# A change to a kernel

A Trainium2 kernel in raw Bass. Each change is traced through the code before it is run; then its result is given, and at the end why.

## The inputs

From the reference program:

~~~python
D_MODEL = 2048
BATCH = 1
SEQ = 256
DEPTH = 1
DEC_BATCH = 8
DEC_SEQ = 4
PAST_LEN = 2048
PAGE_SIZE = 128
D_MIX = D_MODEL
D_ATTN = D_MIX // 2
D_SSM = D_MIX - D_ATTN
HEAD_DIM = 64
N_HEADS = D_ATTN // HEAD_DIM
N_KV_HEADS = N_HEADS // 4
REP = N_HEADS // N_KV_HEADS
D_KV = N_KV_HEADS * HEAD_DIM
ROT_DIM = HEAD_DIM // 4
ROPE_THETA = 500000.0
WINDOW = 128
Q_BLOCK = 128
SSM_CH = 16
N_SSM_GROUPS = D_SSM // SSM_CH
SSM_STATE = 64
PROJ_COLS = D_ATTN + 2 * D_KV + D_SSM
N_EXPERT_GROUPS = 4
EXPERTS_PER_GROUP = 8
N_EXPERTS = N_EXPERT_GROUPS * EXPERTS_PER_GROUP
D_EXPERT = D_MODEL // 4
TOP_K_IN_GROUP = 2
DEEPNORM_ALPHA = (2.0 * DEPTH) ** 0.25
DEEPNORM_BETA = (8.0 * DEPTH) ** -0.25
LN_EPS = 1e-5
kernel_name = 'hymba_s5_swa_sink_hiermoe_deepnorm_adaln_step'
~~~

The reference program's inputs, by name, type and shape:

~~~text
x_prompt: float32 [1, 256, 2048]
x_sample: float32 [8, 4, 2048]
cache_k_win: float32 [1, 8, 128, 4, 64]
cache_v_win: float32 [1, 8, 128, 4, 64]
state_ssm_re: float32 [1, 8, 64, 64]
state_ssm_im: float32 [1, 8, 64, 64]
c_prompt: float32 [1, 2048]
c_sample: float32 [8, 2048]
ada_w: float32 [1, 2048, 12288]
ada_b: float32 [1, 12288]
w_in: float32 [1, 2048, 2560]
attn_sinks: float32 [1, 16]
ssm_lambda_re: float32 [1, 64, 64]
ssm_lambda_im: float32 [1, 64, 64]
ssm_log_step: float32 [1, 64]
ssm_b_re: float32 [1, 64, 64, 16]
ssm_b_im: float32 [1, 64, 64, 16]
ssm_c_re: float32 [1, 64, 16, 64]
ssm_c_im: float32 [1, 64, 16, 64]
ssm_d: float32 [1, 1024]
ssm_glu_w: float32 [1, 1024, 1024]
ssm_glu_b: float32 [1, 1024]
attn_norm_g: float32 [1, 1024]
ssm_norm_g: float32 [1, 1024]
w_out: float32 [1, 2048, 2048]
ln1_g: float32 [1, 2048]
ln1_b: float32 [1, 2048]
router_group_w: float32 [1, 2048, 4]
router_group_b: float32 [1, 4]
router_expert_w: float32 [1, 2048, 32]
router_expert_b: float32 [1, 32]
exp_w_gate: float32 [1, 32, 2048, 512]
exp_w_up: float32 [1, 32, 2048, 512]
exp_w_down: float32 [1, 32, 512, 2048]
ln2_g: float32 [1, 2048]
ln2_b: float32 [1, 2048]
~~~

## The kernel

This version passes the check below. Parts that the changes do not touch are left out, as marked.

~~~python
from contextlib import ExitStack
import numpy as np
import concourse.bass as bass
from concourse import mybir
F32 = mybir.dt.float32
I32 = mybir.dt.int32
ALU = mybir.AluOpType
ACT = mybir.ActivationFunctionType
AX = mybir.AxisListType
P = 128
D = 2048
KD = D // P
# ... lines 13 to 22 left out
E, EPG, NEG, FE = 32, 8, 4, 512
SLOTS = 64
XB = 2 * T // (SLOTS + 1)
NBLK = E + XB
# ... lines 27 to 45 left out
C_ID, C_ONE, C_IOTA, C_ROT, C_SEL, C_N = 0, 128, 256, 320, 368, 528
R_LT, R_E, R_Q, R_ONE, R_SH, R_K, R_J = 0, 128, 160, 161, 162, 163, 171
R_P = R_J + NBLK
# ... lines 49 to 54 left out
I_LIVE, I_N = I_FIRST + E, I_FIRST + E + 1
# ... lines 56 to 161 left out
def build(nc, a, o, scratch):
# ... lines 163 to 172 left out
    with ExitStack() as ctx:
# ... lines 174 to 176 left out
        X = sb("X", [P, 3, D])
        H = sb("H", [P, 3, D])
        MT = sb("MT", [P, KD, T])
# ... lines 180 to 188 left out
        slot_i = sb("slot_i", [P, 3, 2], I32)
# ... lines 190 to 199 left out
        bank = ctx.enter_context(nc.psum_tensor("bank", [P, 8, 512], F32))
        ident = con[:, C_ID:C_ID + P]
# ... lines 202 to 231 left out
        def S(name):
            name = SHARED[name][0] if name in SHARED else name
            if name not in sems:
                sems[name] = ctx.enter_context(nc.semaphore(name))
            return sems[name]
# ... lines 237 to 305 left out
        def load_expert_chunk(sp, e, j, live=None):
# ... lines 307 to 312 left out
            sp.dma_start(ring[:, slot_of[j], :], src.rearrange("o p n -> (o p) n"),
                         cond=live).then_inc(landed[slot_of[j]], 16)
# ... lines 315 to 345 left out
        GX = [later[:, at:at + 512] for at in (4608, 5120, 5632, 9216)]
        GXs = later[:, 9728:10240]
        Ps = Hf[:, 0:1280].rearrange("p (b w) -> p b w", b=NB)
        PTc = Hf[:, 1280:2304].rearrange("p (b r) -> p b r", b=NB)
        PTn = Xf[0:NS, 4608:5632].rearrange("p (b r) -> p b r", b=NB)
        tmp = BCf[:, 0:1024].rearrange("p (i n) -> p i n", i=2)
        SP = BCf[:, 1024:1536]
        rs_row = Hf[0:1, 2704:2704 + SEQ + P]
        sq_out = BCf[:, 1536:1792]
        sum4 = BCf[:, 1792:1792 + NS]
        OS = BCf[:, 3584:4096].rearrange("p (b d) -> p b d", b=NB)
        att = qkv[:, :, 0:DA]
        UNITS = [(n, g) for n in range(2) for g in range(NKV)]
        X_BANK, Y_BANK = 3, 7
        S_BANKS = [[i % 2] for i in range(4)] + [[0, 1]] * 4
        OUT_BANKS = [(4, 5, 6)] * 4 + [(0, 1, 6), (4, 5, 7)] * 2
        TURNS_KT, TURNS_KC, TURNS_HS, TURNS_Q0, TURNS_Q1, TURNS = 0, 3, 7, 12, 15, 18
        L = later
        g_q, b_q = L[:, 8704:9216], L[:, 8192:8704]
        dot, sq_junk, w_s = L[:, 6144:7168].rearrange("p (i n) -> p i n", i=2), L[:, 10752:11264], L[:, 11264:11776]
        R4 = BCf[:, 2048:2560]
        R4T = BCf[:, 1824:1888].rearrange("p (k r) -> p k r", k=KD)
        RW4 = BCf[0:4, 1888:1924]
        rw = BCf[:, 2560:2560 + 576].rearrange("p (k e) -> p k e", k=KD)
        rwg = BCf[:, 3136:3200].rearrange("p (k e) -> p k e", k=KD)
        rwe = BCf[:, 3200:3712].rearrange("p (k e) -> p k e", k=KD)
        rbias = BCf[:, 3712:3748]
        rc = BCf[:, 3748:3748 + R_LTS]
        Q4 = BCf[:, 3968:4096]
        LTS = MODf[:, 32:160]
        RT = Hf[:, 4608:4608 + 960].rearrange("p (i b e) -> p i b e", i=10, b=3)
        SC = Hf[:, 5568:5824].rearrange("p (b q r) -> p b q r", b=2, q=4)
        SCT = Hf[:, 5824:6080].rearrange("p (b t) -> p b t", b=2)
        zero72 = Hf[0:1, 5824:5896]
        SUM = Hf[:, 6080:6128].rearrange("p (b i q) -> p b i q", b=2, i=6)
        sm = Hf[:, 6128:6144]
        Ss, Shs = Xf[:, 4608:5120], Xf[:, 5120:5632]
        LG = Xf[:, 5632:5740].rearrange("p (b e) -> p b e", b=3)
        RK = Xf[:, 5740:5868].rearrange("p (b e) -> p b e", b=4)
        rsm = Xf[:, 5868:5964].rearrange("p (i b c) -> p i b c", i=8, b=3)
        xt = Xf[:, 5964:6092].rearrange("p (i e) -> p i e", i=4)
        xf = Xf[:, 6092:6092 + NBLK]
        xk = Hf[:, 4704:4704 + 160].rearrange("p (e k) -> p e k", k=5)
        kc = MODf[:, 0:16]
        stf = st[:, :, :].rearrange("p b c -> p (b c)")
        E6 = stf[:, 0:12].rearrange("p (b i) -> p b i", b=2)
        rho = stf[:, 28:30]
        ssum = stf[:, 80:84]
        xs, hs_q = X[:, 2, 0:512], H[:, 2, 0:512]
        MTf = MT[:, :, :].rearrange("p k t -> p (k t)")
        zT = MTf[:, 2304:3328].rearrange("p (b k t) -> p b k t", b=2, k=4)
        hT = MTf[:, 3328:3840].rearrange("p (q k t) -> p q k t", q=4, k=4)
# ... lines 398 to 403 stand in the diff
        LAST_BANK = 7
        def mt_nth(i):
            return 6 if i == "samples" else i + 1 if i < 5 else i + 2
        def mt_count(i):
            return 10 if i == "samples" else 2 * i + (8 if i >= 5 else 0)
        def out_done(q):
            return first[("out", q % 4, 3 if q < 4 else 1)] + 1
        def turn_bank(t):
            return 3 + t % 2 if t < TURNS_Q1 else t % 2
        XG = MODf[:, 0:1024].rearrange("p (i n) -> p i n", i=2)
        xT = BCf[:, 0:1024].rearrange("p (i k s) -> p i k s", i=2, k=4)
        SG = BCf[:, 1024:1536]
        AC = BCf[:, 1536:2048]
        aT = BCf[:, 2048:2304].rearrange("p (j s) -> p j s", j=4)
        sel = MODf[:, 1280:1472].rearrange("p (b s) -> p b s", b=3)
        YS = BCf[:, 2560:3584].rearrange("p (j n) -> p j n", j=2)
        hi = slice(64, 128)
        row_edge = MODf[:, 1024:1024 + 2 * E]
        edge_sign, edge_past = MODf[:, 1088:1088 + 2 * E], MODf[:, 1152:1152 + 2 * E]
        row_at, row_valid = MODf[:, 1216:1217], MODf[:, 1217:1218]
        def y_cols(q):
            at = q % 2 * 2 + q // 2
            return slice(512 * at, 512 * at + 512)
        def expert_loops(eng, body, start=0):
            with eng.Fori(start, start + FULL - 1) as it:
                body(it)
            extra = eng.value_load(rint[0:1, I_EXTRA:I_EXTRA + 1], min_val=0, max_val=NBLK - FULL)
            with eng.Fori(start + FULL - 1, start + NBLK - 1) as it:
                with eng.If(extra > it - (start + FULL - 1)):
                    body(it)
                    eng.nop()
                eng.nop()
            eng.nop()
            return extra
        g2_q, b2_q = X[:, 2, 512:1024], X[:, 2, 1024:1536]
        def moe_pool(pool):
            n = first[("out", 3, 1)]
            pool.wait_ge(landed[n % PRE_RING], 16 * (n // PRE_RING + 1))
            for r in range(0, NBLK * SLOTS, P):
                pool.dma_start(y_dram[r:r + P, :].rearrange("p (i n) -> p i n", i=4), spread_mid(con[:, 0:512], 4))\
                    .then_inc(S("y_written"), 16)
            def body(e):
                pool.wait_ge(S("rint_ready"), since("rint_ready") + 4)
                pool.wait_ge(S("y_row"), e)
                pool.indirect_dma_start(y_dram.rearrange("r (c n) -> (r c) n", c=2),
                                        bass.IndirectOffsetOnAxis(ap=y_row[:, :], axis=0),
                                        YS[:, :, :].rearrange("p j n -> p (j n)"), None,
                                        bounds_check=2 * NBLK * SLOTS - 1, oob_is_err=False)\
                    .then_inc(S("y_written"), 16)
# ... lines 453 to 455 left out
        def moe_sp(sp):
            sp.wait_ge(S("rint_ready"), since("rint_ready") + 4)
            live = sp.value_load(rint[0:1, I_LIVE:I_LIVE + 1], min_val=1, max_val=E)
            with sp.Fori(1, E) as e:
                first = sp.value_load(rint[0:1, bass.ds(e + I_FIRST, 1)], min_val=1, max_val=NBLK - 1)
                expert = sp.value_load(rint[0:1, bass.ds(e + I_LIST, 1)], min_val=0, max_val=E - 1)
                for j in range(RING):
                    sp.wait_ge(used, len(plan) + (first - 1) * RING + j + 1)
                    load_expert_chunk(sp, expert, j, live > e)
            tail_sp(sp)
        def moe_dve(dve, rows_done, go, count, xe, end_of, first_of, behind, both, product, lg, gm, m1, m2):
# ... lines 467 to 505 left out
                dve.wait_ge(S("ys_act"), e + 2)
                V.tensor_copy(y_row[:, :], row_valid).then_inc(S("y_row"), 1)
            dve.nop().then_inc(S("ys_dve"), 1)
            select(0)
            for i in range(2, 8):
                rows_done(i)
            some, wide, number = xk[:, :, 0], xk[:, :, 1], rc[:, R_E:R_E + E]
            key, key_at, to_first, first, end, named = (RT[:, i, j, :] for i, j in
                                                        ((3, 0), (3, 1), (3, 2), (8, 0), (8, 1), (8, 2)))
            own, spare = RT[0:E, 5, 0:2, :], RT[0:E, 5, 2, :]
            go(V.memset(xk[:, 0, 1:2], 0.0))
            go(V.tensor_tensor_scan(key_at, ones[:, 0:E], wide, 0.0, ALU.mult, ALU.add))
            go(V.scalar_tensor_tensor(out=key_at, in0=key_at, scalar=WIDE_STEP, in1=number, op0=ALU.mult, op1=ALU.subtract))
            go(V.scalar_tensor_tensor(out=key_at, in0=key_at, scalar=WIDE_FROM, in1=wide, op0=ALU.add, op1=ALU.mult))
            go(V.tensor_tensor(key, key_at, number, ALU.add), V.tensor_tensor(named, some, number, ALU.mult))
            go(V.scalar_tensor_tensor(out=spare, in0=ident[0:E, 0:E], scalar=1.0, in1=key[0:E, :],
                                      op0=ALU.mult, op1=ALU.mult, accum_out=xf[0:E, 3:4]))
            go(*[V.scalar_tensor_tensor(out=RT[0:E, 4, i, :], in0=key[0:E, :], scalar=xf[0:E, 3:4], in1=n[0:E, :],
                                        op0=ALU.is_lt, op1=ALU.mult, accum_out=xf[0:E, 4 + i:5 + i])
                 for i, n in enumerate((xe, some))])
            V.tensor_tensor(own, spread_mid(ident[0:E, 0:E], 2), spread(xf[0:E, 4:6], E), ALU.mult)\
             .then_inc(S("own_ready"), 1)
            dve.wait_ge(S("order_ps"), 1)
            go(V.tensor_copy(first, bank[:, 3, ORDER_AT:ORDER_AT + E]))
            go(V.tensor_tensor(to_first, first, first_of, ALU.subtract), V.tensor_tensor(end, first, xe, ALU.add),
               V.tensor_scalar(row_edge[:, 0:E], first, 2.0 * SLOTS, float(NO_ROW), ALU.mult, ALU.add))
            go(V.scalar_tensor_tensor(out=row_edge[:, E:], in0=count, scalar=2.0, in1=row_edge[:, 0:E],
                                      op0=ALU.mult, op1=ALU.add))
            rows_out(0)
            at, place = rc[0:NBLK, R_P:R_P + 1], bank[0:NBLK, 3, ORDER_AT + E:ORDER_AT + 2 * E]
            for i, (upto, op, part) in enumerate(((end[0:NBLK, :], ALU.is_le, some), (place, ALU.is_equal, named),
                                                  (place, ALU.is_lt, xe))):
                dve_chain.tick(V.scalar_tensor_tensor(out=RT[0:NBLK, 4, i, :], in0=upto, scalar=at, in1=part[0:NBLK, :],
                                                      op0=op, op1=ALU.mult, accum_out=xf[0:NBLK, i:i + 1]))
            go(V.tensor_scalar(behind[0:1, 0:1], end_of[0:1, E - 1:E], float(FULL), None, ALU.subtract),
               V.tensor_reduce(behind[0:1, 1:2].unsqueeze(2), some[0:1, :].unsqueeze(1), AX.X, ALU.add))
            V.nop().then_inc(S("xf_ready"), 1)
            turned_out(0)
            dve.wait_ge(S("xf_ps"), since("xf_ps") + 1)
            V.tensor_copy(rint[0:1, I_EXTRA:I_EXTRA + 1], behind[0:1, 0:1]).then_inc(S("rint_ready"), 1)
            V.tensor_copy(rint[0:1, I_LIVE:I_N], behind[0:1, 1:2]).then_inc(S("rint_ready"), 1)
            V.tensor_scalar(rint[0:1, I_PLACE:I_FIRST], bank[0:1, 3, 0:2 * NBLK], E - 1.0, None, ALU.min)\
             .then_inc(S("rint_ready"), 1)
            V.tensor_copy(rint[0:1, I_FIRST:I_LIVE], bank[0:1, 3, 2 * NBLK:2 * NBLK + E]).then_inc(S("rint_ready"), 1)
            go(V.tensor_tensor(product, both, to_first.unsqueeze(1).unsqueeze(1).to_broadcast([P, 2, 3, E]), ALU.mult))
            moved = rsm[:, 7, :, 0:2]
            go(V.tensor_reduce(moved.rearrange("p b i -> p i b").unsqueeze(3), product, AX.X, ALU.add))
            go(V.scalar_tensor_tensor(out=slot_f[:, :, :], in0=moved, scalar=float(SLOTS), in1=slot_f[:, :, :],
                                      op0=ALU.mult, op1=ALU.add))
            go(V.tensor_scalar(rsm[:, 6, 0, 0:2], slot_f[:, 2, :], 4.0, rc[:, R_Q:R_Q + 1], ALU.mult, ALU.add),
# ... lines 556 to 562 stand in the diff
            V.tensor_tensor(rsm[:, 1, :, :], lg, gm.to_broadcast([P, 3, NEG]), ALU.subtract).then_inc(S("lg_sub"), 1)
            V.tensor_tensor(m2, m2, m1, ALU.subtract).then_inc(S("lg_sub"), 1)
            dve.wait_ge(S("lg_exp"), 2)
            gv = rsm[:, 4, :, 0:1]
            go(V.tensor_reduce(gv, rsm[:, 1, :, :], AX.X, ALU.add))
            go(V.reciprocal(gv, gv), V.tensor_scalar(rsm[:, 5, :, 0:1], m2, 1.0, None, ALU.add))
            go(V.reciprocal(rsm[:, 5, :, 0:1], rsm[:, 5, :, 0:1]))
            go(V.tensor_tensor(cwt[:, :, 0:1], gv, rsm[:, 5, :, 0:1], ALU.mult))
            go(V.tensor_tensor(cwt[:, :, 1:2], cwt[:, :, 0:1], m2, ALU.mult))
            dve_chain.settle(dve)
            for b in range(2):
                x = X[:, b, :]
                dve_chain.tick(V.scalar_tensor_tensor(out=x, in0=x, scalar=E6[:, b, 0:1], in1=GE[:, 0, :],
                                                      op0=ALU.subtract, op1=ALU.mult))
                dve_chain.settle(dve)
                V.scalar_tensor_tensor(out=x, in0=x, scalar=stf[:, 24 + b:25 + b], in1=GE[:, 1, :],
                                       op0=ALU.mult, op1=ALU.add).then_inc(S("x1_ready"), 1)
            dve.wait_ge(S("rint_ready"), since("rint_ready") + 4)
            last = expert_loops(dve, body) + FULL - 1
            at, live = rsm[:, 0, :, 0:2], rsm[:, 1, :, 0:2]
# ... lines 583 to 588 stand in the diff
                go(*[V.tensor_scalar(w[i], iota, at[:, b, i:i + 1], cwt[:, b, i:i + 1], ALU.is_equal, ALU.mult)
# ... lines 590 to 598 stand in the diff
            dve.wait_ge(used, last * RING + len(plan) + RING)
            V.tensor_copy(YS[:, 1, :], bank[:, 5, :]).then_inc(S("dw_ready"), 1)
            tail_dve(dve)
        def moe_act(act):
            def rows_out(it):
                act.wait_ge(S("ga_ps"), it + 1)
                nc.scalar.copy(XG[:, 0, :], bank[:, 0, :]).then_inc(S("rows_ready"), 1)
            def turned_out(it):
                act.wait_ge(S("turn_ps"), it + 1)
                nc.scalar.copy(xT[:, 0, :, :], bank[:, 0, :].rearrange("p (k s) -> p k s", k=4)).then_inc(S("xg_ready"), 1)
            def body(e):
                rows_out(e + 1)
                act.wait_ge(used, len(plan) + e * RING + 8)
                nc.scalar.activation(SG[hi, :], bank[0:64, 2, :], ACT.Silu).then_inc(S("sg_ready"), 1)
                act.wait_ge(S("at_ps"), e + 1)
                nc.scalar.copy(aT, bank[:, 3, 0:256].rearrange("p (j s) -> p j s", j=4)).then_inc(S("at_ready"), 1)
                turned_out(e + 1)
                act.wait_ge(used, len(plan) + (e + 1) * RING)
                act.wait_ge(S("y_written"), Y_FILLED + 16 * e)
                nc.scalar.copy(YS[:, 0, :], bank[:, 4, :]).then_inc(S("ys_act"), 1)
            act.nop().then_inc(S("ys_act"), 1)
            rows_out(0)
            turned_out(0)
            act.wait_ge(S("lg_sub"), 1)
            nc.scalar.activation(rsm[:, 1, :, :], rsm[:, 1, :, :], ACT.Exp).then_inc(S("lg_exp"), 1)
            act.wait_ge(S("lg_sub"), 2)
            nc.scalar.activation(rsm[:, 3, :, 0:1], rsm[:, 3, :, 0:1], ACT.Exp).then_inc(S("lg_exp"), 1)
            act.wait_ge(S("rint_ready"), since("rint_ready") + 4)
            last = expert_loops(act, body) + FULL - 1
            for i in range(5):
                act.wait_ge(S("g2_ps"), i + 1)
                dst = G2[:, 512 * i:512 * i + 512] if i < 4 else G2s
                nc.scalar.copy(dst, bank[:, G2_BANKS[i], :]).then_inc(S("g2_ready"), 1)
            act.wait_ge(S("g2_ps"), 6)
            nc.scalar.copy(SWT.rearrange("p b t -> p (b t)"), bank[:, 0, 0:3 * P]).then_inc(S("g2_ready"), 1)
            act.wait_ge(used, last * RING + len(plan) + 8)
            nc.scalar.activation(SG[hi, :], bank[0:64, 2, :], ACT.Silu).then_inc(S("sg_ready"), 1)
            act.wait_ge(S("at_ps"), last + 1)
            nc.scalar.copy(aT, bank[:, 3, 0:256].rearrange("p (j s) -> p j s", j=4)).then_inc(S("at_ready"), 1)
            act.wait_ge(S("y_written"), 16 * last + Y_FILLED)
            act.nop()
            act.wait_ge(used, last * RING + len(plan) + 9)
            act.nop().then_inc(S("y_all"), 1)
            act.wait_ge(used, last * RING + len(plan) + RING)
            nc.scalar.copy(YS[:, 0, :], bank[:, 4, :]).then_inc(S("g2_ready"), 1)
            nc.scalar.activation(srms[:, 0:1], rms[:, 0:1], ACT.Sqrt)
            tail_act(act)
        def moe_pe(pe):
            def gather_first(it):
                pe.wait_ge(S("sel_ready"), it + 1)
# ... lines 649 to 653 left out
                pe.matmul(bank[:, 3, ORDER_AT:ORDER_AT + 2 * E], ones[0:E, :],
                          RT[0:E, 5, 0:2, :].rearrange("p i e -> p (i e)"), start=True, stop=True)\
                  .then_inc(S("order_ps"), 1)
                gather_samples()
            def gather_rows(i, b):
                for h in range(2):
                    q = 2 * i + h
                    pe.matmul(bank[64 * h:64 * h + 64, i, :], sel[:, b, :], H[:, b, 512 * q:512 * q + 512],
                              start=(b == 0), stop=False)
            def gather_samples():
                for q in range(4):
                    r = slice(32 * q, 32 * q + 32)
                    mm = pe.matmul(bank[64 * (q % 2):64 * (q % 2) + 64, q // 2, :], sel[r, 2, :], H[r, 2, 0:512],
                                   start=False, stop=True)
                mm.then_inc(S("ga_ps"), 1)
            def turn(it):
                pe.wait_ge(S("rows_ready"), 2 * it + 2)
                for i in range(2):
                    for k in range(4):
                        mm = pe.transpose(bank[:, i, P * k:P * k + P], XG[:, i, k:512:4], ident)
                mm.then_inc(S("turn_ps"), 1)
            def next_rows(e, k):
                if k == 4:
                    pe.wait_ge(S("sel_ready"), e + 2)
                    gather_rows(0, 0)
                    gather_rows(0, 1)
                elif k == 8:
                    gather_rows(1, 0)
                    gather_rows(1, 1)
                elif k == 12:
                    gather_samples()
            def gate2(x):
                r = slice(32 * x, 32 * x + 32)
                pe.matmul(bank[:, G2_BANKS[x], :], con[r, C_SEL:C_SEL + P], MOD[r, 3, :], start=True, stop=True)\
                  .then_inc(S("g2_ps"), 1)
            def last_weights(k):
                if k == 4:
                    pe.wait_ge(S("mod_ready"), 5)
                    gate2(0)
                    gate2(1)
                elif k == 8:
                    gate2(2)
                    gate2(3)
                elif k == 12:
                    pe.wait_ge(S("g2_ready"), 2)
                    for g in range(4):
                        r = slice(32 * g, 32 * g + 32)
                        mm = pe.matmul(bank[r, G2_BANKS[4], :], con[r, C_SEL + P:C_SEL + P + NS], MOD[r, 3, :],
                                       start=True, stop=True)
# ... lines 703 to 709 stand in the diff
                for k in range(KD):
                    between(k)
                    for i in range(2):
                        j = 2 * (k // 4) + i
                        at = slot_of[j]
                        if k % 4 == 0:
                            pe.wait_ge(landed[at], 16 * (last_slot_uses[at] + 1) + 16 * place)
                        q = k // 4
                        mm = pe.matmul(bank[64 * i:64 * i + 64, 2, :], xT[:, q // 2, k % 4, 64 * (q % 2):64 * (q % 2) + 64],
                                       ring[:, at, 512 * (k % 4):512 * (k % 4) + 512], start=(k == 0), stop=(k == KD - 1))
                        if k % 4 == 3:
                            mm.then_inc(used, 1)
            def down(e, place):
                pe.wait_ge(S("rint_ready"), since("rint_ready") + 4)
                pe.wait_ge(S("act_ready"), e + 1)
                for j in range(4):
                    mm = pe.transpose(bank[:, 3, SLOTS * j:SLOTS * j + SLOTS], AC[hi, j:FE:4], ident[hi, 64:128])
                mm.then_inc(S("at_ps"), 1)
                pe.wait_ge(S("at_ready"), e + 1)
                pe.wait_ge(S("ys_act"), e + 1)
                pe.wait_ge(S("ys_dve"), e + 1)
                for j in range(4):
                    at = slot_of[8 + j]
                    pe.wait_ge(landed[at], 16 * (last_slot_uses[at] + 1) + 16 * place)
                    for c in range(4):
                        mm = pe.matmul(bank[64 * (c % 2):64 * (c % 2) + 64, 4 + c // 2, :], aT[:, j, :],
                                       ring[:, at, 512 * c:512 * c + 512], start=(j == 0), stop=(j == 3))
                    mm.then_inc(used, 1)
            def place_of(e):
                return pe.value_load(rint[0:1, bass.ds(e + I_PLACE, 1)], min_val=0, max_val=E - 1)
            def body(e):
                place = place_of(e)
                gate_up(e, place, lambda k: next_rows(e, k))
                turn(e + 1)
                down(e, place)
            gather_first(0)
            turn(0)
            pe.wait_ge(S("xf_ready"), since("xf_ready") + 1)
            for i in range(3):
                mm = pe.matmul(bank[0:1, 3, NBLK * i:NBLK * i + NBLK], xf[0:NBLK, i:i + 1], ident[0:NBLK, 0:NBLK],
                               start=True, stop=True)
            mm.then_inc(S("xf_ps"), 1)
            pe.wait_ge(S("rint_ready"), since("rint_ready") + 4)
            last = expert_loops(pe, body) + FULL - 1
            place = place_of(last)
            gate_up(last, place, last_weights)
            down(last, place)
            tail_pe(pe)
        Y = ring[:, 6:10, :].rearrange("p (b i) d -> p b i d", i=2)
        Yq, xq, mq = [ring[:, 10, 512 * i:512 * i + 512] for i in range(2)], X[:, 2, 0:512], st[:, 2, :]
        SW, SW2, SWT = (MTf[:, 3328:3712].rearrange("p (b t) -> p b t", b=3), MTf[:, 3712:3840],
                        MTf[:, 3968:4352].rearrange("p (b t) -> p b t", b=3))
        G2_BANKS = (0, 1, 6, 7, 1)
        F_ORDER = [2, 0, 1]
        Y_BANKS = {2: [7], 0: [0, 1, 2, 3], 1: [4, 5, 6, 7]}
        Y_FROM = {2: 0, 0: 1, 1: 5}
        S2 = stf[:, 32:48].rearrange("p (b i q) -> p b i q", b=2, i=2)
        M2 = stf[:, 48:60].rearrange("p (b i) -> p b i", b=2)
# ... lines 768 to 773 stand in the diff
                                            bass.IndirectOffsetOnAxis(ap=slot_i[:, b, i:i + 1], axis=0))\
                        .then_inc(S(f"y_in{b}"), 16)
            pool.wait_ge(S("x1_ready"), 2)
            pool.dma_start(GE[:, 0, :], a["ln2_g"].to_broadcast([P, D])).then_inc(S("ln2_in"), 16)
            pool.dma_start(GE[:, 1, :], a["ln2_b"].to_broadcast([P, D])).then_inc(S("ln2_in"), 16)
            for x, t in (("ln2_g", g2_q), ("ln2_b", b2_q)):
                for q in range(4):
                    pool.dma_start(t[32 * q:32 * q + 32, :], a[x][:, 512 * q:512 * q + 512].to_broadcast([32, 512]))\
                        .then_inc(S("ln2_in"), 16)
        def tail_sp(sp):
            sp.wait_ge(S("smp_out"), 1)
            for q in range(4):
                sp.dma_start(o["y_sample"].rearrange("b t d -> (b t) d")[:, 512 * q:512 * q + 512],
                             xq[32 * q:32 * q + 32, :]).then_inc(S("out_done"), 16)
            for b in range(2):
                for h in range(2):
                    c = slice(h * D // 2, (h + 1) * D // 2)
                    sp.wait_ge(S("x_out"), 2 * b + h + 1)
                    sp.dma_start(o["y_prompt"][0, P * b:P * b + P, c], X[:, b, c]).then_inc(S("out_done"), 16)
            for j in range(RING):
                sp.wait_ge(landed[j], 16 * (last_slot_uses[j] + E))
# ... lines 795 to 819 stand in the diff
                    pe.matmul(bank[:, 7, 0:2], Q4, mq[:, 16:18], start=True, stop=True).then_inc(S("smp_mom"), 1)
        def tail_act(act):
            act.wait_ge(S("x_sum"), 1)
            nc.scalar.activation(Yq[1], xq, ACT.Square, accum_out=mq[:, 17:18]).then_inc(S("x_sq"), 1)
            for b in range(2):
                for q in range(4):
                    c = slice(512 * q, 512 * q + 512)
                    act.wait_ge(S("x_sum"), 2 + 4 * b + q)
                    nc.scalar.activation(Y[:, b, 1, y_cols(q)], X[:, b, c], ACT.Square, accum_out=S2[:, b, 1, q:q + 1])\
                      .then_inc(S("x_sq"), 1)
                if b == 0:
                    act.wait_ge(S("ln_var"), LN_DONE["ln2"] + 1)
                    nc.scalar.activation(mq[:, 27:28], mq[:, 26:27], ACT.Sqrt).then_inc(S("ln_std"), 1)
            for b in range(2):
                act.wait_ge(S("ln_var"), LN_DONE["ln2"] + 2 + b)
                nc.scalar.activation(M2[:, b, 4:5], M2[:, b, 3:4], ACT.Sqrt).then_inc(S("ln_std"), 1)
        def tail_dve(dve):
            V = nc.vector
            def go(i):
                dve_chain.tick(i)
                dve_chain.settle(dve)
            def add(n, y, at, gain, x, total):
                dve.wait_ge(S("y_ps"), n)
                go(V.tensor_tensor(y, bank[:, at, :], gain, ALU.mult))
                V.scalar_tensor_tensor(out=x, in0=x, scalar=ALPHA, in1=y, op0=ALU.mult, op1=ALU.add, accum_out=total)\
                 .then_inc(S("x_sum"), 1)
            def sums(b):
                for q in range(4):
                    c = slice(512 * q, 512 * q + 512)
                    add(Y_FROM[b] + q + 1, Y[:, b, 0, y_cols(q)], Y_BANKS[b][q], G2[:, c], X[:, b, c], S2[:, b, 0, q:q + 1])
            def moments(b):
                m = M2[:, b, :]
                dve.wait_ge(S("x_sq"), 5 + 4 * b)
                go(V.tensor_reduce(m[:, 0:2].unsqueeze(2), S2[:, b, :, :], AX.X, ALU.add))
                go(V.tensor_scalar(m[:, 0:2], m[:, 0:2], 1.0 / D, None, ALU.mult))
                go(V.tensor_tensor(m[:, 2:3], m[:, 0:1], m[:, 0:1], ALU.mult))
                V.scalar_tensor_tensor(out=m[:, 3:4], in0=m[:, 1:2], scalar=EPS, in1=m[:, 2:3],
                                       op0=ALU.add, op1=ALU.subtract).then_inc(S("ln_var"), 1)
            def norm(b):
                m = M2[:, b, :]
                dve.wait_ge(S("ln_std"), LN_DONE["ln2"] + 2 + b)
                go(V.reciprocal(m[:, 5:6], m[:, 4:5]))
                for h in range(2):
                    c = slice(h * D // 2, (h + 1) * D // 2)
                    x = X[:, b, c]
                    go(V.scalar_tensor_tensor(out=x, in0=x, scalar=m[:, 0:1], in1=GE[:, 0, c], op0=ALU.subtract, op1=ALU.mult))
                    V.scalar_tensor_tensor(out=x, in0=x, scalar=m[:, 5:6], in1=GE[:, 1, c], op0=ALU.mult, op1=ALU.add)\
                     .then_inc(S("x_out"), 1)
            dve.wait_ge(S("g2_ready"), 5)
            add(1, Yq[0], 7, G2s, xq, mq[:, 16:17])
# ... lines 870 to 887 left out
        with nc.Block() as block:
# ... lines 889 to 914 left out
            def _(pool):
# ... lines 916 to 969 left out
                for i, s in ((0, "k"), (1, "v")):
                    cache = (KC, VC)[i]
                    new = slice(DA + DKV * i, DA + DKV * i + DKV)
# ... lines 973 to 1025 left out
            def _(act):
# ... lines 1027 to 1085 left out
                for half in range(2):
                    act.wait_ge(used, first[("qkv", 3 + half, 3)] + 1)
                    for m in (4 * half, 4 * half + 1):
                        u_out(nc.scalar.copy, m, "u_act")
                    if half == 0:
# ... lines 1091 to 1198 left out
                def exps(i):
                    n = UNITS[i][0]
                    w = slice(0, 2 * P) if n else slice(P, 2 * P)
# ... lines 1202 to 1249 left out
                def squares(q, blocks=(0, 1)):
                    c = q - 4
                    for b in blocks:
                        cols = slice(512 * c, 512 * c + 512)
# ... lines 1254 to 1308 left out
            def _(dve):
# ... lines 1310 to 1315 left out
                dve_chain.tick(V.tensor_tensor(sum9, ident[:, 0:32], ident[:, 32:64], ALU.add))
                for g in range(2, 4):
                    dve_chain.settle(dve)
                    dve_chain.tick(V.tensor_tensor(sum9, sum9, ident[:, 32 * g:32 * g + 32], ALU.add))
# ... lines 1320 to 1413 left out
                def ab_part(i, k):
# ... lines 1415 to 1421 left out
                    for h in range(2):
                        r, c = slice(64 * h, 64 * h + 64), slice(16 * h, 16 * h + 16)
# ... lines 1424 to 1427 left out
                def h_quarter(j):
                    ks = slice(4 * j, 4 * j + 4)
# ... lines 1430 to 1455 left out
                def go(*ins):
                    for i in ins:
                        dve_chain.tick(i)
                    dve_chain.settle(dve)
# ... lines 1460 to 1477 left out
                while n < NPC:
                    pc, ps = spread(c[:, :, n - 1], n), spread(s[:, :, n - 1], n)
                    lo, hi = slice(0, n), slice(n, 2 * n)
# ... lines 1481 to 1500 left out
                for half in range(2):
                    dve.wait_ge(used, first[("qkv", 3 + half, 3)] + 1)
                    for m in (4 * half + 2, 4 * half + 3):
                        u_out(V.tensor_copy, m, "u_ready")
                def states(m):
                    q4 = slice(4 * m, 4 * m + 4)
# ... lines 1507 to 1601 left out
                for j in range(3):
                    nb = min(3, NB - 3 * j)
                    src = bank[:, j, 0:160 * nb].rearrange("p (b w) -> p b w", b=nb)
                    bs = slice(3 * j, 3 * j + nb)
# ... lines 1606 to 1623 left out
                go(V.tensor_tensor(sum4, ident[:, 0:32], ident[:, 32:64], ALU.add))
                go(V.tensor_tensor(sum4, sum4, ident[:, 64:96], ALU.add))
                V.tensor_tensor(sum4, sum4, ident[:, 96:128], ALU.add).then_inc(S("sum4_ready"), 1)
# ... lines 1627 to 1634 left out
                def samples_attended():
                    dve.wait_ge(S("so_ps"), 1)
                    for g in range(NKV):
                        r = slice(32 * g, 32 * g + 32)
                        src = bank[r, 0:4, :].rearrange("p j (b n) -> p (j b) n", b=2)[:, :, HD * g:HD * g + HD]
                        V.tensor_tensor(OS[r, :, :], src, spread(sden[r, :], HD), ALU.mult).then_inc(S("so_ready"), 1)
                def head(i):
                    n, g = UNITS[i]
                    w = slice(0, 2 * P) if n else slice(P, 2 * P)
# ... lines 1644 to 1677 left out
                def blocks_out(q):
                    cols = slice(512 * q, 512 * q + 512)
# ... lines 1680 to 1684 left out
                def samples_out(q):
                    r = slice(32 * (q % 4), 32 * (q % 4) + 32)
# ... lines 1687 to 1757 left out
                def last_block(q, b, between=None):
                    c = q - 4
                    cols = slice(512 * c, 512 * c + 512)
# ... lines 1761 to 1784 left out
                def moments(at, n, x):
                    dve.wait_ge(S("smp_ps"), since("smp_ps") + n)
                    go(V.tensor_scalar(sm[:, at:at + 2], bank[:, 6, x:x + 2], 1.0 / D, None, ALU.mult))
                    go(V.tensor_tensor(sm[:, at + 2:at + 3], sm[:, at:at + 1], sm[:, at:at + 1], ALU.mult))
                    V.scalar_tensor_tensor(out=sm[:, at + 3:at + 4], in0=sm[:, at + 1:at + 2], scalar=EPS,
                                           in1=sm[:, at + 2:at + 3], op0=ALU.add, op1=ALU.subtract).then_inc(S("ms_ready"), 1)
# ... lines 1791 to 1851 left out
                def first_max(l, m, eq, key):
# ... lines 1853 to 1856 left out
                    go(V.tensor_reduce(rsm[:, 7, :, 0:1], eq, AX.X, ALU.max))
                    go(V.tensor_tensor(eq, eq, rsm[:, 7, :, 0:1].to_broadcast([P, 3, n]), ALU.is_equal))
                lg, le = LG[:, :, 0:NEG], LG[:, :, NEG:]
                gm, goh = rsm[:, 0, :, 0:1], RT[:, 0, :, 0:NEG]
# ... lines 1861 to 1868 left out
                m1, m2, o1, o2 = rsm[:, 2, :, 0:1], rsm[:, 3, :, 0:1], RT[:, 3, :, 0:EPG], RT[:, 4, :, 0:EPG]
# ... lines 1870 to 1903 left out
            def _(pe):
                pe.wait_ge(S("con_in"), 16)
                pe.wait_ge(S("silu_c"), 1)
                for k in range(KD):
                    mm = pe.transpose(bank[:, 7, NROW * k:NROW * k + NROW], crow[:, k:D:KD], ident[0:NROW, 0:NROW])
# ... lines 1909 to 1928 left out
                def u_part(half, j):
                    pe.wait_ge(S("ht_ready"), 5 * j + 5)
                    w = arrived(pe, first[("qkv", 3 + half, j)]).rearrange("p (k n) -> p k n", k=4)
                    for m in range(4):
                        for k in range(4):
                            mm = pe.matmul(bank[:, 4 * half + m, 0:T], w[:, k, P * m:P * m + P], MT[:, 4 * j + k, :],
                                           start=(j == 0 and k == 0), stop=(j == 3 and k == 3))
                    mm.then_inc(used, 1)
                def b_turned(i):
# ... lines 1938 to 1940 left out
                    for q in range(4):
                        mm = pe.transpose(bank[:, 6, P * q:P * q + P], ABr[:, c, 4 * m + q, :, :].rearrange("p r n -> p (r n)"), ident)
# ... lines 1943 to 1946 left out
                pe.transpose(bank[:, 7, 224:256], vrow, ident[0:32, 0:32])
                for k in range(4):
                    pe.transpose(bank[:, 7, 256 + 8 * k:264 + 8 * k], abrow[:, k:512:4], ident[0:8, 0:8])
                pe.wait_ge(S("cw_ready"), 1)
                for i in range(7):
                    mm = pe.transpose(bank[:, 7, NP * i:NP * i + NP], cw[:, i, :], ident[0:NP, 0:NP])
                mm.then_inc(S("co_ps"), 1)
                for i in range(12):
# ... lines 1955 to 1958 left out
                    for k in range(4):
                        d = 512 * (i % 4) + k
                        mm = pe.transpose(bank[:, i % 4, n * k:n * k + n], X[0:n, b, d:d + 509:4], ident[0:n, 0:n])
# ... lines 1962 to 1965 left out
                for c in range(2):
                    for j in range(2):
                        mm = pe.transpose(bank[:, 6, 256 * c + P * j:256 * c + P * j + P], srow[:, j, c, :], ident)
# ... lines 1969 to 1972 left out
                for i in range(4):
                    for m in range(4):
                        mm = pe.transpose(bank[:, i, P * m:P * m + P], Cw[:, i // 2, 4 * (i % 2) + m, :], ident)
# ... lines 1976 to 2015 left out
                def taps(h):
# ... lines 2017 to 2019 left out
                    for m in range(4):
                        for k in range(2):
                            for c in range(2):
                                for q in range(4):
                                    p = 16 * h + 4 * m + q
                                    g = slice(32 * q, 32 * q + 32)
# ... lines 2026 to 2030 left out
                def ssm_out(m):
# ... lines 2032 to 2035 left out
                    for k in range(QC):
                        for q in range(4):
                            g = slice(32 * q, 32 * q + 32)
# ... lines 2039 to 2049 left out
                def turn(t, n, tiles):
                    if t >= 2:
                        pe.wait_ge(S("turned"), t - 1)
                    for x, src in enumerate(tiles):
                        m = src.shape[1]
                        mm = pe.transpose(bank[0:m, turn_bank(t), n * x:n * x + n], src, ident[0:n, 0:n])
# ... lines 2056 to 2111 left out
                def by_quarters(b, v, at):
                    for g in range(4):
                        r = slice(32 * g, 32 * g + 32)
                        mm = pe.matmul(bank[r, b, :], con[r, C_SEL + at:C_SEL + at + NS], MOD[r, v, :], start=True, stop=True)
# ... lines 2116 to 2137 left out
                for b in range(NB):
                    for g in range(NKV):
                        h = slice(64 * (g % 2), 64 * (g % 2) + 64)
# ... lines 2141 to 2149 left out
                for i in range(4):
                    w = slice(0, WIN) if i < 2 else slice(WIN, 160)
                    for b in range(4):
                        src = Ps[:, 4 * (i % 2) + b, w]
                        mm = pe.transpose(bank[0:src.shape[1], i, P * b:P * b + P], src, ident)
                    mm.then_inc(S("spt_ps"), 1)
                def scores(i):
                    n, g = UNITS[i]
                    h = slice(64 * (g % 2), 64 * (g % 2) + 64)
# ... lines 2159 to 2168 left out
                def project(q, half, between=None):
                    k0 = 4 * half + (8 if q < 4 else 0)
                    b0, b1, b2 = OUT_BANKS[q]
                    w = arrived(pe, first[("out", q % 4, k0 // 4)]).rearrange("p (m n) -> p m n", m=4)
                    for k in range(4):
                        for b, x in ((0, b0), (1, b1)):
                            pe.matmul(bank[:, x, :], MT[:, k0 + k, P * b:P * b + P], w[:, k, :],
                                      start=(half == 0 and k == 0), stop=(half == 1 and k == 3))
                        if between:
                            between(k)
                    if half == 0 and 0 < q < 4:
                        pe.wait_ge(S("x_smp"), q)
                    for k in range(4):
                        mm = pe.matmul(bank[32 * k:32 * k + 32, b2, :], MT[:, k0 + k, SEQ:T], w[:, k, :],
                                       start=(half == 0), stop=(half == 1))
                    mm.then_inc(used, 1)
                def sum_parts(q):
                    r = slice(32 * (q % 4), 32 * (q % 4) + 32)
                    pe.wait_ge(S("parts_ready"), q + 1)
                    pe.matmul(bank[r, OUT_BANKS[q][2], :], sum4, SP, start=True, stop=True).then_inc(S("sum_ps"), 1)
                def heads_in(i):
# ... lines 2190 to 2192 left out
                    for k in range(2):
                        f = 256 * g + P * k
                        mm = pe.transpose(bank[:, 3, P * k:P * k + P], att[:, n, f:f + P], ident)
                    mm.then_inc(S("mt_ps"), 1)
                def samples_in():
                    pe.wait_ge(S("so_in"), 16)
                    pe.wait_ge(S("mt_free"), mt_count("samples"))
                    for f in range(8):
                        mm = pe.transpose(bank[:, 3, NS * f:NS * f + NS], att[0:NS, 2, P * f:P * f + P], ident[0:NS, 0:NS])
# ... lines 2202 to 2245 left out
                for i, (n, g) in enumerate(UNITS):
# ... lines 2247 to 2267 left out
                    for j in js:
                        for r in range(REP):
                            mm = pe.transpose(bank[:, 2 + j, P * r:P * r + P], Pb[i % 2][:, r, P * j:P * j + P], ident)
# ... lines 2271 to 2297 left out
                def s_quarter(c):
                    r = slice(32 * c, 32 * c + 32)
# ... lines 2300 to 2305 left out
                def z_turn(c, b):
                    pe.wait_ge(S("zs_ready"), since("zs_ready") + 2 * c + b + 1)
                    for k in range(4):
                        mm = pe.transpose(bank[:, OUT_BANKS[4 + c][b], P * k:P * k + P],
                                          H[:, b, 512 * c + k:512 * c + 512:4], ident)
# ... lines 2311 to 2323 left out
                for k in range(4):
                    mm = pe.transpose(bank[:, 4, P * k:P * k + P], R4[:, k:512:4], ident)
# ... lines 2326 to 2381 left out
                for k in range(4):
                    mm = pe.transpose(bank[:, 6, P * k:P * k + P], H[:, 2, k:512:4], ident)
# ... lines 2384 to 2390 left out
                for b in range(2):
                    mm = pe.transpose(bank[:, 0, P * b:P * b + P], SC[:, b, :, :].rearrange("p q r -> p (q r)"), ident)
# ... lines 2393 to 2399 left out
                def k4(i):
                    b, q = i % 2, (2 + i // 2) % 4
                    r = slice(32 * q, 32 * q + 32)
# ... lines 2403 to 2455 left out
~~~

## The check

Each version is built for the chip and then run in the instruction-level simulator with its race detector on. The run must end, and the outputs must be finite and agree with the reference within bounds. A version can fail by a data race, a semaphore race, a deadlock, NaN or inf, wrong values, a read of memory that it has not written, or a refusal by the build. The simulator fills memory that was never written with NaN and refuses most reads of bytes that still belong to an earlier tile.

## Change 1, to the kernel above

~~~diff
--- before.py
+++ after.py
@@ -398,6 +398,9 @@
         G2, G2s = MTf[:, 0:2048], MTf[:, 2048:2560]
         DW = MTf[:, 2560:3328].rearrange("p (b i n) -> p b i n", b=3, i=2)
         DR = MTf[:, 3840:3968]
+        DWH = MTf[:, 2560:2816].rearrange("p (g t) -> p g t", g=4)
+        PAIRf, HALF_AT = MTf[:, 4352:4360], 384
+        PAIR = PAIRf.rearrange("p (b i v) -> p b i v", b=2, i=2)
         S_BANK, L_BANK = 2, 3
         ORDER_AT = 256
         H2_BANKS = [0, 1, 4, 5, 6, 2, 0, 4]
@@ -556,7 +559,7 @@
                V.tensor_scalar(rsm[:, 6, 1:3, 0:2], slot_f[:, 0:2, :], float(SLOTS), None, ALU.add),
                V.tensor_copy(row_at, rc[:, R_W:R_W + 1]),
                V.memset(edge_sign[:, 0:E], 1.0), V.memset(edge_sign[:, E:], -1.0))
-            go(V.tensor_copy(slot_i[:, 0:2, :], rsm[:, 6, 1:3, 0:2]), V.tensor_copy(slot_i[:, 2, :], rsm[:, 6, 0, 0:2]))
+            go(V.tensor_copy(slot_i[:, 2, :], rsm[:, 6, 0, 0:2]))
             select(1)
             dve.wait_ge(used, len(plan))
             V.tensor_tensor(MOD[:, 3, :], bank[:, LAST_BANK, :], MOD[:, 3, :], ALU.add).then_inc(S("mod_ready"), 1)
@@ -583,6 +586,7 @@
             go(V.tensor_scalar(at, slot_f[:, :, :], 2.0 * SLOTS, None, ALU.add),
                V.scalar_tensor_tensor(out=live, in0=slot_f[:, :, :], scalar=-2.0 * SLOTS, in1=cwt[:, :, :],
                                       op0=ALU.is_lt, op1=ALU.mult))
+            go(V.tensor_copy(PAIR[:, :, :, 0], rsm[:, 6, 1:3, 0:2]), V.tensor_copy(PAIR[:, :, :, 1], live[:, 0:2, :]))
             iota = spread_mid(con[:, C_IOTA:C_IOTA + SLOTS], 2)
             for b in range(3):
                 w = [t.rearrange("p (h s) -> p h s", h=2) for t in (SW[:, b, :], SW2)]
@@ -590,9 +594,17 @@
                      for i in range(2)])
                 V.tensor_tensor(w[0], w[0], w[1], ALU.add).then_inc(S("dw_ready"), 1)
                 dve.wait_ge(S("dw_ready"), b + 1)
-            for b in range(3):
+            for i in range(2):
+                V.tensor_scalar(DW[:, 2, i, :], ident, live[:, 2, i:i + 1], None, ALU.mult).then_inc(S("dw_ready"), 1)
+            half = bank[:, 0, HALF_AT:HALF_AT + 8].rearrange("p (g v) -> p g v", g=4)
+            dve.wait_ge(S("g2_ps"), 6)
+            V.tensor_copy(slot_i[:, 0:2, :].rearrange("p b h -> p (b h)"), half[:, :, 0]).then_inc(S("dw_ready"), 1)
+            go(V.tensor_copy(PAIRf[:, 0:4], half[:, :, 1]))
+            for g in range(4):
                 for i in range(2):
-                    V.tensor_scalar(DW[:, b, i, :], ident, live[:, b, i:i + 1], None, ALU.mult).then_inc(S("dw_ready"), 1)
+                    h = slice(64 * i, 64 * i + 64)
+                    V.tensor_scalar(DWH[h, g, :], ident[h, h], PAIRf[h, g:g + 1], None, ALU.mult)\
+                     .then_inc(S("dw_ready"), 1)
             dve.wait_ge(S("sg_ready"), last + 1)
             V.tensor_tensor(AC[hi, :], SG[hi, :], bank[hi, 2, :], ALU.mult).then_inc(S("act_ready"), 1)
             dve.wait_ge(S("y_written"), 16 * last + Y_FILLED)
@@ -703,7 +715,12 @@
                     mm.then_inc(S("g2_ps"), 1)
                     pe.wait_ge(S("dw_ready"), 3)
                     for b in range(3):
-                        mm = pe.transpose(bank[:, 0, P * b:P * b + P], SW[:, b, :], ident)
+                        pe.transpose(bank[:, 0, P * b:P * b + P], SW[:, b, :], ident)
+                    for g in range(4):
+                        for i in range(2):
+                            at = HALF_AT + 2 * g
+                            mm = pe.matmul(bank[64 * i:64 * i + 64, 0, at:at + 2], ident[:, 64 * (g % 2):64 * (g % 2) + 64],
+                                           PAIR[:, g // 2, i, :], start=True, stop=True)
                     mm.then_inc(S("g2_ps"), 1)
             def gate_up(e, place, between):
                 pe.wait_ge(S("xg_ready"), 2 * e + 2)
@@ -768,6 +785,8 @@
         def tail_pool(pool):
             pool.wait_ge(S("y_all"), since("y_all") + 1)
             for b in F_ORDER:
+                if b < 2:
+                    pool.wait_ge(S("dw_ready"), 6)
                 for i in range(2):
                     rows = y_dram[:, :] if b < 2 else y_dram.rearrange("s (q n) -> (s q) n", q=4)
                     pool.indirect_dma_start(Y[:, b, i, :] if b < 2 else Yq[i], None, rows,
@@ -795,25 +814,28 @@
             sp.wait_ge(S("out_done"), 128)
         def tail_pe(pe):
             pe.wait_ge(S("g2_ready"), 7)
-            pe.wait_ge(S("dw_ready"), 10)
+            pe.wait_ge(S("dw_ready"), 15)
             def last_rows(b, q, at):
                 h = slice(64 * (q % 2), 64 * (q % 2) + 64)
                 t = slice(32 * q, 32 * q + 32) if b == 2 else slice(0, P)
                 pe.matmul(bank[t, at, :], SWT[h, b, t], YS[h, q // 2, :], start=True, stop=False)
             for q in range(4):
                 last_rows(2, q, 7)
-            for b in range(2):
-                for q in range(4 - b):
-                    last_rows(b, q, Y_BANKS[b][q])
             for b in F_ORDER:
+                if b < 2:
+                    for q in range(4 - b):
+                        last_rows(b, q, Y_BANKS[b][q])
                 pe.wait_ge(S(f"y_in{b}"), 32)
                 for q, at in enumerate(Y_BANKS[b]):
                     if b == 1 and q == 3:
                         pe.wait_ge(S("mom_read"), 1)
                         last_rows(b, q, at)
                     for i in range(2):
-                        y = Y[:, b, i, y_cols(q)] if b < 2 else Yq[i]
-                        mm = pe.matmul(bank[:, at, :], DW[:, b, i, :], y, start=False, stop=(i == 1))
+                        if b < 2:
+                            mm = pe.matmul(bank[64 * i:64 * i + 64, at, :], DWH[:, 2 * b + i, :], Y[:, b, i, y_cols(q)],
+                                           start=False, stop=True)
+                        else:
+                            mm = pe.matmul(bank[:, at, :], DW[:, b, i, :], Yq[i], start=False, stop=(i == 1))
                     mm.then_inc(S("y_ps"), 1)
                 if b == 0:
                     pe.wait_ge(S("x_sq"), 1)
~~~

### Trace

1. The hunks, in order.
 - Names: `DWH` = MTf 2560:2816, `PAIRf` = MTf 4352:4360, `PAIR` is its (b i v) view, `HALF_AT` = 384.
 - `slot_i[:, 0:2, :]` is no longer written before `select(1)`; only row 2 is.
 - After the expert loops, DVE fills `PAIR` from `rsm[:, 6, 1:3, 0:2]` and `live[:, 0:2, :]`.
 - The six diagonals `DW` become two for b = 2, one `slot_i` copy out of bank 0, one weight copy out of bank 0, and eight half diagonals `DWH`. `dw_ready` changes.
 - PE `last_weights(12)` gains eight [64, 2] matmuls into bank 0, columns 384:392, before `g2_ps` 6.
 - `tail_pool` waits `dw_ready` 6 before the gathers of b = 0 and b = 1.
 - `tail_pe` waits 15 instead of 10, `last_rows` of b < 2 moves into the loop, and b < 2 uses half matmuls.

2. Space and aliasing. MT has 16 x T columns. D_MODEL, SEQ and samples give T = 256 + 32 = 288, so MTf has 4608 columns and 4360 fits. `SWT` ends at 4352. `DWH` ends at 2816, and `DW[:, 2]` is 3072:3328, so they are disjoint. `G2s` ends at 2560. `PAIR` is written after the loops and after `dve.wait_ge(used, len(plan))`, when the planned PE work on MT is done. Closed on the printed users.

3. Does `rsm[:, 6, 1:3, 0:2]` survive until its new, late read? Printed writes after it go to rsm rows 1, 3, 4, 5, 0 and 1 again (`at`, `live`). `rsm` is Xf 5868:5964, which is X[:, 2, 1772:1868]. `g2_q` and `b2_q` do not serve as a threat: the later bindings are X[:, 2, 512:1536]. Lines 467 to 505 hold the body and `select` and are left out; nothing printed writes row 6. The first write is in a `go`, hence settled.

4. The permutation by hand. For g = 1 (b 0, second half), i = 1: output partitions 64:128, columns 386:388, stationary `ident[:, 64:128]`, moving `PAIR[:, 0, 1, :]`. Partition 64 + t receives choice 1's slot and weight for token 64 + t. For i = 0, partition t receives choice 0's pair of the same token. For g = 3: b 1, second half, columns 390:392. The highest column is 391, inside 512.
 `slot_i` viewed as (b h) receives `half[:, :, 0]` in the order g = 2b + h, which matches. The gather `Y[:, b, i, :]` with `slot_i[:, b, i:i+1]` then holds choice 0 in the lower and choice 1 in the upper partitions for tokens 64i to 64i + 63.
 `DWH[h, g, :]` is `ident[h, h]` times the weight, a 64 x 64 diagonal in each half. The matmul with `DWH[:, 2 * b + i, :]` sums both choices into output rows 64i onward. The values are right. Slots stay below 2560, exact in fp32, and the same ident route already carries the `xf` indices.

5. Accumulation flags. `last_rows(b, q, at)` writes all 128 partitions with `start=True`, so bits are set in all four quadrants. The two half matmuls use `start=False` on different quadrants and add. By the Trainium skill's PSUM page, bits are per quadrant and column, so neither half disturbs the other. In `last_weights` each small matmul's `start=True` clears bits, not data, and the transposes in 0:384 remain readable. Closed.

6. Semaphore `dw_ready`. SW gives 1, 2, 3. The two `DW[:, 2]` give 5, `slot_i` gives 6, eight `DWH` give 14, and the final YS copy gives 15. `tail_pe` waits 15, Pool waits 6. Only DVE increments it, in queue order. The tail PE therefore has every weight; Pool has its indices. `slot_i[:, 2, :]`, which Pool reads for b = 2, is disjoint from 0:2. Closed.

7. Is there a cycle? DVE waits `g2_ps` 6. Its increments are four `gate2`, one sample gate, one final. At k = 12 PE needs `g2_ready` 2 and `dw_ready` 3; DVE gave 3 before its wait, and ACT gives 2 from `g2_ps` 2. `act_ready` of the last expert comes after DVE's wait, but PE needs it only in `down`. Pool's wait for 6 depends on nothing Pool must still do. No cycle.

8. `PAIR` hazards. Both copies stand in a `go`, settled before SW, so `dw_ready` 3 covers PE's reads. The overwrite `PAIRf[:, 0:4]` follows `g2_ps` 6, attached to the last of the eight matmuls, which complete in order. It is settled before the `DWH` scalars read it. Closed.

9. Who touches bank 0 after `g2_ps` 6? DVE: `dve.wait_ge(S("g2_ps"), 6)`, then `V.tensor_copy(slot_i..., half[:, :, 0])` and `go(V.tensor_copy(PAIRf[:, 0:4], half[:, :, 1]))`, partitions 0:128 of bank 0. ACT: `act.wait_ge(S("g2_ps"), 6)`, then `nc.scalar.copy(SWT..., bank[:, 0, 0:3 * P])`, also partitions 0:128 of bank 0. Does anything order them? ACT's copy increments `g2_ready` to 6, and DVE waits `g2_ready` 5 only in `tail_dve`. DVE's copy increments `dw_ready` to 6, for which ACT has no wait. Nothing orders the pair; both are released by one increment.

10. Disjoint columns do not help. The PSUM page of the Trainium skill says two different engines on one bank and quadrant collide, ScalarE read with VectorE read included, at disjoint columns too. ACT's 384 columns take a few hundred nanoseconds, and DVE's two short reads begin from the same event. DVE's earlier work after `dw_ready` 3 is two 128-column diagonals, while PE performs three transposes and eight matmuls, so overlap is likely. Before the change DVE had no access to bank 0 at this point. The neighbouring evacuations keep banks apart: ACT takes bank 4 and DVE bank 5 for YS.

11. Reuse of bank 0 by PE: `last_rows(0, 0, 0)` comes after `g2_ready` 7 and `dw_ready` 15, past both readers. Banks 4, 5, 6 for b = 1 are evacuated by the same waits, and q = 3 still waits `mom_read`. `y_ps` counts are 1, 4, 4 as before, matching `Y_FROM`. Operands start at partition 0 or 64, inputs of one DVE instruction in the same quadrant. Closed.

12. Weighing. Values, counts, aliasing and liveness close. One fault stands: ACT's and DVE's unordered reads of bank 0 after `g2_ps` 6, a PSUM bank conflict. What remains uncertain is whether the detector counts read against read; the chip does. The forecast is a bank conflict.

Verdict before the run: it fails with a data race (chance of passing: 42 in 100).

### Result

The version failed with a data race.

~~~text
PsumBankConflict: PSUM bank conflict (core 0): Activation READ(bank) and the earlier DVE READ(bank) both use PSUM bank 0, partitions 0-31, and nothing orders them: the earlier instruction is DVE instruction #1344 and engine Activation is only synchronized with DVE instructions through #1340.
Prior Instruction I-3124 : DVE TensorCopy out=[dt.float32@MT_set+4352:[[4608, 128], [1, 4]]] in=[dt.float32@bank_set+385:[[4096, 128], [2, 4]]]  update:S[dve_self]++1
Current Instruction I-1534 : ACT TensorCopy wait:S[g2_ps]>=6 out=[dt.float32@MT_set+3968:[[4608, 128], [1, 384]]] in=[dt.float32@bank_set:[[4096, 128], [1, 384]]]  update:S[g2_ready]++1
~~~

## Trying a fix

Step 9 found it: DVE #1344 is the `PAIRf` weight copy (bank 0 from column 385); ACT's 384-column `SWT` copy is synchronized only through #1340. DVE must wait for ACT's completed read: `g2_ready` 6, which also implies `g2_ps` 6 and covers both DVE copies.

~~~diff
--- before.py
+++ after.py
@@ -598,5 +598,5 @@
                 V.tensor_scalar(DW[:, 2, i, :], ident, live[:, 2, i:i + 1], None, ALU.mult).then_inc(S("dw_ready"), 1)
             half = bank[:, 0, HALF_AT:HALF_AT + 8].rearrange("p (g v) -> p g v", g=4)
-            dve.wait_ge(S("g2_ps"), 6)
+            dve.wait_ge(S("g2_ready"), 6)
             V.tensor_copy(slot_i[:, 0:2, :].rearrange("p b h -> p (b h)"), half[:, :, 0]).then_inc(S("dw_ready"), 1)
             go(V.tensor_copy(PAIRf[:, 0:4], half[:, :, 1]))
~~~

ACT raises `g2_ready` to 6 on completing its bank 0 read, so both DVE reads follow it, and PE's last small matmul by way of ACT. ACT reaches 6 without needing any later DVE work, so no cycle appears; its increment to 7 is ordered after the six counted. The next PE writes to bank 0 still wait for `dw_ready` 15. The remaining risk is a hidden fault, such as left-out code overwriting `rsm` row 6 or columns of `PAIR`. Chance of passing: 86 in 100.

The patched version passed the check.

The run confirms that waiting for `g2_ready` 6 orders the reported pair, and the forecast's left-out-line risks did not show; the patched version was not run on a chip. This cures the fault and keeps the whole change. It gives up any overlap of ACT's `SWT` copy with the two DVE reads. The opposite order would also serve: ACT could wait for `dw_ready` 7 before its copy, because the first `DWH` scalar is issued only after `go` has settled the weight copy. That version was not run.

## Why change 1 failed

The rule comes from the message and the PSUM page of the Trainium skill: accesses by two engines to one bank and quadrant must be ordered, two reads included. Before the change ACT alone evacuated this bank at this point, so its wait for PE was enough. A chip would be exposed: the page reports `PSUM_COLLISION` and mostly wrong data for colliding reads. Whether the two overlap on a given run is not shown.

The trace in hindsight. The forecast of a failure was right. Step 9 decided it, and step 10 supplied the rule for reads at disjoint columns.

The recount agrees: `dw_ready` reaches 3, 5, 6, 14 and 15, `g2_ps` reaches 6, and MTf has 4608 columns. The result settles step 12's doubt whether the checker counts a read against a read. Step 3 rests partly on left-out lines for the body and `select`; step 10's "overlap is likely" is an estimate that no run tested. The patched version passed, so no second fault showed behind the first.

To carry over. When a change gives a second engine a read of a PSUM bank that another engine already evacuates after the same semaphore value, and the two share a 32-partition quadrant, check that a wait, or a chain of waits, orders the two readers, even if their columns differ.
